# A change to a kernel

A Trainium2 kernel in Tile. Each change is traced through the code before it is run; then its result is given, and at the end why.

## The inputs

From the reference program:

~~~python
D_MODEL = 1024
BATCH = 1
SEQ = 256
DEPTH = 2
N_HEADS = 16
HEAD_DIM = D_MODEL // N_HEADS
CONV_WIDTH = 31
D_FF = ((8 * D_MODEL // 3) + 127) // 128 * 128
N_EXPERTS = 8
TOP_K = 2
Q_BLOCK = 128
EPS = 1e-6
N_A_LAYERS = (DEPTH + 1) // 2
N_B_LAYERS = DEPTH - N_A_LAYERS
N_DENSE = (DEPTH + 1) // 2
N_MOE = DEPTH // 2
FORGET_BIAS_MEAN = 2.0
N_MIXERS = 2
N_POOL_LAYERS = (DEPTH + 1) // 2
N_ATTN_LAYERS = DEPTH // 2
POOL_WINDOWS = (2, 4, 8, 16)
N_POOL_GROUPS = len(POOL_WINDOWS)
POOL_GC = D_MODEL // N_POOL_GROUPS
HEAD_DIM_2 = 64
N_HEADS_2 = D_MODEL // HEAD_DIM_2
N_KV_HEADS = 4
N_GROUPS = N_HEADS_2 // N_KV_HEADS
WINDOW = 128
BLOCK = 128
QKV_DIM = (N_HEADS_2 + 2 * N_KV_HEADS) * HEAD_DIM_2
D_FF_2 = 2816
CONV_W = 3
RMS_EPS = 1e-6
_drawn_inputs = setup_inputs
def setup_inputs(seed=0):
    out = dict(first_inputs(seed))
    for name, value in second_inputs(seed + 1).items():
        if name != "x":
            out[name + "_2"] = value
    return out
def setup_inputs(seed=0):
    import zlib
    import numpy as np
    out = dict(_drawn_inputs(seed))
    spreads = {}
    factors = {'pool_b_2': 2.817, 'attn_b_qkv_2': 4.136, 'ffn_conv_b_2': 3.291}
    for name, (base, spread) in spreads.items():
        noise = np.random.default_rng([zlib.crc32(name.encode()), seed]).standard_normal(out[name].shape)
        drawn = base * np.exp(spread * noise) if base else spread * noise
        out[name] = jnp.asarray(drawn.astype(out[name].dtype))
    for name, factor in factors.items():
        out[name] = (out[name] * factor).astype(out[name].dtype)
    return out
~~~

## The kernel

This version passes the check below. Parts that the changes do not touch are left out, as marked.

~~~python
import numpy as np
import concourse.bass as bass
import concourse.tile as tile
from concourse import mybir
F32 = mybir.dt.float32
F32R = mybir.dt.float32r
I32 = mybir.dt.int32
AF = mybir.ActivationFunctionType
ALU = mybir.AluOpType
AX = mybir.AxisListType
PSUM = bass.MemoryType.PSUM
P = 128
S = 256
# ... lines 14 to 21 left out
TAPS = 31
HEAD_SCALE = 0.125
# ... lines 24 to 27 left out
HIGH_BUFS = 4
LOW_BUFS = 3
VECS = ["gm0", "gf0", "gkv", "gm1", "gf1", "gfin", "hm0", "hf0", "hm1", "hf1", "hfin"]
# ... lines 31 to 33 left out
CONST_B = [("pb", 8), ("psc", 8), ("bq", 8), ("bk", 2), ("sink", 16),
# ... lines 35 to 52 left out
def unit_plan():
    u = []
    for p in range(4):
        u.append(("conv", "colm", "conv_w_in", 1024 + 256 * p))
        u.append(("conv", "colm", "conv_w_in", 256 * p))
    for p in range(4):
        u.append(("conv", "row", "conv_w_out", 256 * p))
    def ffn(ph, gate, up, g0, u0, down):
        for p in range(NP_FF):
            u.append((ph, "col", gate, g0 + 256 * p))
            u.append((ph, "col", up, u0 + 256 * p))
            if p > 1:
                u.append((ph, "row", down, 256 * (p - 2)))
        for p in (NP_FF - 2, NP_FF - 1):
            u.append((ph, "row", down, 256 * p))
    ffn("ffn", "gate", "up", 0, 0, "down")
    for p in range(4):
        u.append(("att", "col", "w_kvf", 256 * p))
    for what in ATT1:
        if what[0] == "q":
            u.append(("att", "col", "w_q", 256 * int(what[1])))
        elif what[0] == "v":
            u.append(("att", "half", "w_kvf", (4 * int(what[2]), 1024 + 512 * int(what[1]))))
        elif what[0] == "o" and what[-1] != "+":
            u.append(("att", "row", "w_o", 256 * int(what[1])))
    for e in range(NE):
        for c in range(5):
            for w in ("mgate", "mup"):
                for k0 in (0, 4):
                    u.append(("moe", "half", (w, e), (k0, 512 * c)))
            for r in range(2):
                u.append(("moe", "row", ("mdown", e), 512 * c + 256 * r))
        for k0 in (0, 4):
            u.append(("moe", "both", e, (k0, 2560)))
        u.append(("moe", "row", ("mdown", e), 2560))
    u.append(("pool", "pool", "pool", 0))
    ffn("ffa", "in0", "in0", FF, 0, "out0")
    u.append(("at2", "col", "qkv", 1024))
    for what in ATT2:
        if what[0] == "q":
            u.append(("at2", "colq", "qkv", int(what[1])))
        elif what[0] == "v":
            u.append(("at2", "col", "qkv", 1280))
        elif what[0] == "o" and what[-1] != "+":
            u.append(("at2", "rowq", "o2", int(what[1])))
    ffn("ffb", "in1", "in1", FF, 0, "out1")
    return u
PLAN = unit_plan()
def moe_unit(e, c, part):
    return e * EXP_UNITS + 6 * c + part
def moe_order():
    seq = [(e, c) for e in range(NE) for c in range(6)]
    out = []
    for i, (e, c) in enumerate(seq):
# ... lines 107 to 113 left out
BAND = -1
def consumption(phases):
    order = []
    base = {}
    for i, (ph, *_r) in enumerate(PLAN):
        base.setdefault(ph, i)
    for ph in ("conv", "ffn", "att", "moe", "pool", "ffa", "at2", "ffb"):
        if ph not in phases:
            continue
        idx = [i for i, r in enumerate(PLAN) if r[0] == ph]
        if ph == "moe":
            order += [base["moe"] + k for k in moe_order()]
        elif ph == "pool":
            order += [BAND] + idx
        else:
            order += idx
    return order, base
def pack_weights(I):
# ... lines 132 to 143 left out
    ws = np.empty((len(PLAN), P, 2048), np.float32)
    cols = np.concatenate([np.arange(64 * h, 64 * h + 64) for h in QPERM])
    for i, (_ph, kind, name, a) in enumerate(PLAN):
# ... lines 147 to 151 left out
        if kind == "both":
            k0, n0 = a
            for j, w in enumerate((src["mgate", name], src["mup", name])):
# ... lines 155 to 198 left out
def pack_consts(I):
# ... lines 200 to 207 left out
    c.update({
        "gm0": vec(I["mix_norm"][0]), "gf0": vec(I["ffn_norm"][0]), "gkv": vec(I["kv_norm"]),
        "gm1": vec(I["mix_norm"][1]), "gf1": vec(I["ffn_norm"][1]), "gfin": vec(I["final_norm"]),
# ... lines 211 to 216 left out
        "pb": vec(I["pool_b_2"][0]), "psc": vec(I["pool_scale_2"][0]),
# ... lines 218 to 227 left out
    a = np.concatenate([c[n] for n, _ in CONST_A], axis=1)
    b = np.concatenate([c[n] for n, _ in CONST_B], axis=1)
    late = np.concatenate([c[n] for n, _ in CONST_C] + [c["hrow"]], axis=1)
    return np.ascontiguousarray(a), np.ascontiguousarray(b), np.ascontiguousarray(late)
def pack(I):
    I = {k: np.asarray(v) for k, v in I.items()}
    ca, cb, cc = pack_consts(I)
    x = np.ascontiguousarray(I["x"][0].reshape(S, NT, P).transpose(2, 1, 0))
    return {"xt": x, "band": band_constants(), "ca": ca, "cb": cb, "cc": cc, "ws": pack_weights(I)}
class Stream:
    def __init__(self, nc, pools, ws, band, order, native):
        self.nc, self.ws, self.band, self.order, self.native = nc, ws, band, order, native
        self.rawp, self.hp, self.lp = pools
# ... lines 241 to 246 stand in the diff
            return
        t = room
        if t is None:
            t = self.rawp.tile([P, 2048], F32, name="raw")
        else:
            self.beyond.add(i)
        if self.order[i] < 0:
            self.nc.sync.dma_start(out=t[:, 0:BANDS[4]], in_=self.band)
        else:
            self.nc.sync.dma_start(out=t, in_=self.ws[self.order[i]])
        self.raw[i] = t
        self.nload += 1
    def load_halves(self, between):
        for i in range(2):
            self.raw[i] = self.rawp.tile([P, 2048], F32, name="raw")
        for m in range(2):
            for i in range(2):
                w = slice(1024 * m, 1024 * m + 1024)
                self.nc.sync.dma_start(out=self.raw[i][:, w], in_=self.ws[self.order[i], :, w])
# ... lines 266 to 268 left out
    def fill(self):
        while self.nload < len(self.order):
# ... lines 271 to 273 left out
                self.load(self.spare.pop(0))
            else:
                break
    def lend(self, tiles):
        self.spare, self.lent = list(tiles), True
        self.fill()
# ... lines 280 to 301 stand in the diff
            self.nl += 1
        self.fill()
    def cur(self, ahead=0):
        i = self.pos + ahead
        return (self.raw[i], None) if i in self.native else (self.hi[i], self.lo[i])
    def adv(self):
        i = self.pos
        if i in self.native:
            self.raw.pop(i)
        else:
            self.hi.pop(i)
            self.lo.pop(i)
        self.pos += 1
# ... lines 315 to 324 left out
class Builder:
    def __init__(self, tc, A, phases, ctx):
# ... lines 327 to 331 left out
        self.hp = ep(tc.tile_pool(name="hp", bufs=HIGH_BUFS))
        self.lp = ep(tc.tile_pool(name="lp", bufs=LOW_BUFS))
        self.b8 = ep(tc.tile_pool(name="b8", bufs=6))
        self.wk = ep(tc.tile_pool(name="wk", bufs=2))
        self.sm = ep(tc.tile_pool(name="sm", bufs=3))
# ... lines 337 to 340 left out
        self.ca = self.cp.tile([P, NA], F32, name="ca")
        self.cb = self.cp.tile([P, NB], F32, name="cb")
        nv = 8 * len(VECS)
        nc.sync.dma_start(out=self.ca[:, 0:nv], in_=A["ca"][:, 0:nv])
        for b in range(2):
            nc.sync.dma_start(out=self.x[:, 4 * b:4 * b + 4, :], in_=A["xt"][:, 4 * b:4 * b + 4, :])
# ... lines 347 to 352 stand in the diff
        self.ident = self.c("ident")
        self.one = self.c("one")
        self.identr = self.cp.tile([P, P], F32R, name="identr")
        self.cmaskr = self.cp.tile([P, P], F32R, name="cmaskr")
        self.dummy = self.cp.tile([P, 1], F32, name="dummy")
        nc.gpsimd.memset(self.dummy, 0.0)
# ... lines 359 to 361 left out
    def c(self, name, i=0, n=None):
        if name in OFF_A:
            t, (o, w) = self.ca, OFF_A[name]
        elif name in OFF_C:
            t, (o, w) = self.cc, OFF_C[name]
        else:
            t, (o, w) = self.cb, OFF_B[name]
        if n is None:
            return t[:, o:o + w]
        return t[:, o + i:o + i + n]
    def big(self, dt, name):
        return self.b8.tile([P, 2048], dt, name=name, tag="b8")
# ... lines 374 to 381 left out
    def unit_B(self, tag, xs):
        H, L = self.st.cur()
        ps = self.bank(tag)
        for m in range(2):
            o = ps[:, m * S:(m + 1) * S]
            for k in range(NT):
                w = slice(k * 256 + m * P, k * 256 + m * P + P)
                a = slice(k * S, (k + 1) * S)
                if L is None:
# ... lines 391 to 394 left out
    def acc_new(self):
        return [self.bank("acc") for _ in range(4)]
    def unit_down(self, acc, acts, first, last, tiles=range(NT)):
        units = [self.st.cur(i) for i in range(len(acts))]
        for j in tiles:
            o = acc[j // 2][:, (j % 2) * S:(j % 2 + 1) * S]
            for i, (xh, xl) in enumerate(acts):
                H, L = units[i]
                for m in range(2):
                    w = slice(m * 1024 + j * P, m * 1024 + j * P + P)
                    a = slice(m * S, (m + 1) * S)
                    self.mm3(o, H[:, w], L[:, w], xh[:, a], xl[:, a],
                             first and i == 0 and m == 0 and j % 2 == 0, last and i == len(acts) - 1 and m == 1)
    def unit_down_rows(self, acc, acts, last, ts=range(2)):
        units = [self.st.cur(i) for i in range(len(acts))]
        for t in ts:
            for q in range(2):
                for i, (xh, xl) in enumerate(acts):
                    H, L = units[i]
                    for m in range(2):
                        a = slice(m * S + t * P, m * S + t * P + P)
                        w = slice(m * 1024 + q * 512, m * 1024 + q * 512 + 512)
                        self.mm3(acc[2 * t + q], xh[:, a], xl[:, a], H[:, w], L[:, w], False,
# ... lines 418 to 423 left out
    def parts(self):
        t = self.wk.tile([P, 1024], F32R, name="parts", tag="y4", bufs=3)
        return t[:, 0:512], t[:, 512:1024]
    def split(self, src, h, l):
        self.nc.scalar.activation(out=h, in_=src, func=AF.Copy)
        self.nc.vector.tensor_tensor(out=l, in0=src, in1=h.bitcast(F32), op=ALU.subtract)
    def rows(self, t, b):
        return t[:, b * 512:(b + 1) * 512]
    def x2(self, b):
        return self.x[:, 2 * b:2 * b + 2, :].rearrange("p a s -> p (a s)")
# ... lines 434 to 444 left out
    def plus(self, t, u):
        self.nc.vector.tensor_tensor(out=t, in0=t, in1=u, op=ALU.add)
        return t
    def fold(self, t):
        return self.plus(t[:, 0:S], t[:, S:2 * S])
    def rstd(self, ss):
        v = self.sm.tile([P, 2], F32, name="v")
        self.nc.vector.tensor_scalar(v, ss, 1.0 / D, EPS, op0=ALU.mult, op1=ALU.add)
# ... lines 453 to 455 left out
    def rsqrt(self, v, n=2):
# ... lines 457 to 460 left out
        nc.vector.tensor_scalar(y.bitcast(I32), yi, -1, 0x5F3759DF, op0=ALU.mult, op1=ALU.add)
        for _ in range(3):
# ... lines 463 to 471 left out
    def newton(self, v, y, n):
# ... lines 473 to 478 left out
        nc.vector.scalar_tensor_tensor(y2, b, 1.5, y, op0=ALU.add, op1=ALU.mult)
# ... lines 480 to 482 left out
    def bcast_mm(self, r, tag):
        ps = self.bank(tag)
        for t in range(2):
            self.mm(ps[:, t * P:(t + 1) * P], r[:, t:t + 1].to_broadcast([P, P]), self.ident, True, True)
        return ps
    def bcast_out(self, ps, name="rb"):
        rb = self.wk.tile([P, S], F32, name=name, tag="rb")
        self.nc.scalar.activation(out=rb, in_=ps[:, :S], func=AF.Copy)
        return rb
    def rb2(self, rb):
        return rb[:, None, :].to_broadcast([P, 2, S])
    def v2(self, t):
        return t.rearrange("p (a s) -> p a s", a=2)
    def square(self, b):
        sq = self.wk.tile([P, 512], F32, name="sq", tag="w1", bufs=4)
        self.nc.scalar.activation(out=sq, in_=self.x2(b), func=AF.Square)
        return sq
    def gained_h(self, b, gain, xs):
        for j in (2 * b, 2 * b + 1):
            self.nc.scalar.activation(out=xs[0][:, j * S:(j + 1) * S], in_=self.x[:, j, :], func=AF.Copy,
                                      scale=self.c(gain, j, 1))
    def gained_l(self, b, gain, xs):
        for j in (2 * b, 2 * b + 1):
            w = slice(j * S, (j + 1) * S)
            self.nc.vector.scalar_tensor_tensor(xs[1][:, w], self.x[:, j, :], self.c(gain, j, 1),
                                                xs[0][:, w].bitcast(F32), op0=ALU.mult, op1=ALU.subtract)
    def added(self, acc, bias=None):
        def upd(b):
            if bias is None:
                self.nc.vector.tensor_tensor(out=self.x2(b), in0=self.x2(b), in1=acc[b], op=ALU.add)
                return
            for j in (2 * b, 2 * b + 1):
                self.nc.vector.scalar_tensor_tensor(
                    self.x[:, j, :], acc[b][:, (j % 2) * S:(j % 2 + 1) * S],
                    self.c(bias, j, 1), self.x[:, j, :], op0=ALU.add, op1=ALU.add)
        return upd
    def residual(self, upd, gain):
        xs = (self.big(F32R, "xh"), self.big(F32R, "xl")) if gain else None
        sqs = []
        for b in range(4):
            if upd is not None:
                upd(b)
# ... lines 525 to 528 left out
            if b > 1:
                self.plus(sqs[0], sqs[b - 1])
            sqs.append(self.square(b))
        if xs:
            self.gained_l(3, gain, xs)
        total = self.fold(self.plus(sqs[0], sqs[3]))
# ... lines 535 to 538 left out
    def conv(self):
        nc, st = self.nc, self.st
        W = TAPS - 1 + S
        xg = self.big(F32, "xg")
        self.table(AF.Sigmoid)
        sqs = []
        for b in range(4):
            sqs.append(self.square(b))
# ... lines 547 to 549 left out
            if b:
                self.plus(sqs[0], sqs[b])
        total = self.fold(sqs[0])
        xr = self.big(F32, "xr")
        cc = self.big(F32, "cc")
        def emit(fs, n=99):
            while fs and n:
# ... lines 557 to 563 left out
        def diag(p, k0):
            dg = self.big(F32, "dg")
            n = min(8, PE_TAPS[p] - k0)
            def one(k):
                for m in range(2):
                    i = m * n + k
                    nc.scalar.activation(out=dg[:, i * P:(i + 1) * P], in_=self.ident, func=AF.Copy,
                                         scale=self.c("cwdw", (2 * p + m) * TAPS + k0 + k, 1))
# ... lines 572 to 585 left out
        def glu(p, gps, aps, up, m):
            w = slice(m * S, (m + 1) * S)
# ... lines 588 to 594 left out
            nc.scalar.activation(out=t, in_=g, func=AF.Sigmoid, bias=self.c("cbin", 8 + 2 * p + m, 1))
            nc.vector.scalar_tensor_tensor(up[:, m * W + TAPS - 1:(m + 1) * W], a, self.c("cbin", 2 * p + m, 1), t,
                                           op0=ALU.add, op1=ALU.mult)
        def tap_act(p, up, i):
            k = PE_TAPS[p] + i
            d = self.rows(cc, p) if i == 0 else self.wk.tile([P, 512], F32, name="pr", tag=("sg", "us")[i % 2])
            for m in range(2):
                w = self.c("cwdw", (2 * p + m) * TAPS + k, 1)
                o, u = d[:, m * S:(m + 1) * S], up[:, m * W + k:m * W + k + S]
                if i == 0:
                    nc.scalar.activation(out=o, in_=u, func=AF.Identity, scale=w, bias=self.c("cbdw", 2 * p + m, 1))
                else:
                    nc.scalar.activation(out=o, in_=u, func=AF.Copy, scale=w)
            if i:
                nc.gpsimd.tensor_tensor(out=self.rows(cc, p), in0=self.rows(cc, p), in1=d, op=ALU.add)
            if i > 2 or p:
                emit(diags, 1)
        def tap(p, up, m, k):
# ... lines 613 to 617 left out
            else:
                nc.vector.scalar_tensor_tensor(o, u, w, o, op0=ALU.mult, op1=ALU.add)
        def taps_add(p, *banks):
            for ps in banks:
                nc.vector.tensor_tensor(out=self.rows(cc, p), in0=self.rows(cc, p), in1=ps, op=ALU.add)
# ... lines 623 to 633 left out
        def centre(b):
            nc.vector.tensor_tensor(out=self.v2(self.rows(cc, b)), in0=self.v2(self.rows(cc, b)),
                                    in1=self.rb2(mub), op=ALU.subtract)
        def squares(b):
            sq[b] = self.wk.tile([P, 512], F32, name="csq", tag="y4", bufs=3)
            nc.scalar.activation(out=sq[b], in_=self.rows(cc, b), func=AF.Square)
# ... lines 640 to 651 left out
        for p in range(4):
            gps, aps = self.bank("g"), self.bank("g")
            ups.append(padded())
            accs.append([self.bank("acc") for _ in range(2)])
            up = ups[p]
            if p == 0:
# ... lines 658 to 664 left out
                for b in range(4):
                    nc.vector.tensor_tensor(out=self.v2(self.rows(xr, b)), in0=self.v2(self.rows(xg, b)),
                                            in1=self.rb2(rb), op=ALU.mult)
# ... lines 668 to 714 left out
        for b in range(3):
            emit(left[1], 1)
            centre(b)
            squares(b)
# ... lines 719 to 722 left out
        for b in (1, 2):
            nc.gpsimd.tensor_tensor(out=sq[0], in0=sq[0], in1=sq[b], op=ALU.add)
        taps_add(3, lps)
        squares(3)
# ... lines 727 to 729 left out
        for col, t in ((0, self.rows(cc, 3)), (4, sq[3])):
            half = self.wk.tile([P, S], F32, name="half", tag="rb")
            nc.vector.tensor_tensor(out=half, in0=t[:, 0:S], in1=t[:, S:2 * S], op=ALU.add)
# ... lines 733 to 739 left out
        nc.vector.tensor_scalar(v, ss[:, 4:8:2], 1.0 / D, EPS, op0=ALU.mult, op1=ALU.add)
        d2 = self.sm.tile([P, 2], F32, name="dmu2")
        nc.vector.scalar_tensor_tensor(d2, d, -1.0, d, op0=ALU.mult, op1=ALU.mult)
        nc.vector.tensor_tensor(out=v, in0=v, in1=d2, op=ALU.add)
# ... lines 744 to 748 left out
        sh, sl = self.big(F32R, "sh"), self.big(F32R, "sl")
        def low(b):
            nc.vector.tensor_tensor(out=self.rows(sl, b), in0=self.rows(cc, b),
                                    in1=self.rows(sh, b).bitcast(F32), op=ALU.subtract)
        for b in range(4):
            w = self.v2(self.rows(cc, b))
            nc.vector.tensor_tensor(out=w, in0=w, in1=self.rb2(rb[:, 0:S]), op=ALU.mult)
            nc.vector.tensor_tensor(out=w, in0=w, in1=self.rb2(drb[:, 0:S]), op=ALU.subtract)
            for j in (2 * b, 2 * b + 1):
                o = cc[:, j * S:(j + 1) * S]
                nc.scalar.activation(out=o, in_=o, func=AF.Silu, scale=self.c("lng", j, 1),
                                     bias=self.c("lnb", j, 1))
            nc.scalar.activation(out=self.rows(sh, b), in_=self.rows(cc, b), func=AF.Copy)
# ... lines 762 to 777 left out
    def ffn(self, xs, total, conv=None, rows=None):
        nc, st = self.nc, self.st
        acc = None
        rb = None
        def scaled(ps, name):
            t = self.wk.tile([P, 512], F32, name=name)
            nc.vector.tensor_tensor(out=self.v2(t), in0=self.v2(ps), in1=self.rb2(rb), op=ALU.mult)
# ... lines 785 to 787 left out
        def convolved(ps, tile0, name):
# ... lines 789 to 794 left out
            for m in range(2):
                nc.scalar.activation(out=o[:, m * S:(m + 1) * S], in_=up[:, m * W:m * W + S], func=AF.Identity,
                                     scale=self.c(f"fw{conv}", 3 * (tile0 + m), 1),
                                     bias=self.c(f"fb{conv}", tile0 + m, 1))
# ... lines 799 to 861 left out
    def gates_f(self, xs, rb, wfh, wfl):
# ... lines 863 to 870 left out
        nc.vector.tensor_scalar(z, z, self.c("bf")[:16, :], None, op0=ALU.add)
        e = self.wk.tile([16, S], F32, name="fe", tag="w1", bufs=4)
        nc.scalar.activation(out=e, in_=z, func=AF.Abs)
        nc.scalar.activation(out=e, in_=e, func=AF.Exp, scale=-1.0)
        nc.scalar.activation(out=e, in_=e, func=AF.Ln, bias=1.0)
        nc.vector.scalar_tensor_tensor(z, z, 0.0, e, op0=ALU.min, op1=ALU.subtract)
# ... lines 877 to 905 left out
    def gates_rows(self, dram, pair):
        t = self.wk.tile([P, 512], F32, name="ck", tag=("us", "sg")[pair % 2])
        src = dram[2 * pair:2 * pair + 2, :].rearrange("h s -> (h s)")[None, :].to_broadcast([P, 512])
        self.nc.gpsimd.dma_start(out=t, in_=src)
        return t
    def att_scores(self, q, qo, kt, ko, g, bias, top, low, sinks=None):
        nc = self.nc
        w = (slice(0, P), slice(P, 384))
        ss, tops, dens = [], {}, {}
        def score(i):
            half = slice(64 * (i % 2), 64 * (i % 2) + 64)
# ... lines 917 to 920 left out
            ss.append(bias(4 * g + i, ps))
        def maxima(i):
            m = tops[i] = self.sm.tile([P, 2], F32, name="mx", bufs=4)
            for t in range(2):
                yield lambda t=t: nc.vector.tensor_reduce(out=m[:, t:t + 1], in_=ss[i][:, w[t]], op=ALU.max, axis=AX.X,
                                                          negate=sinks is None)
            def last():
                nm = m if sinks is None else top(4 * g + i, m)
                dens[i] = self.softmax_exp(ss[i], nm, None if sinks is None else sinks[:, 4 * g + i:4 * g + i + 1])
            yield last
        def quotients(i):
            d, es = dens[i]
            if es is not None:
                yield lambda: nc.vector.tensor_tensor(out=d, in0=d, in1=es, op=ALU.add)
# ... lines 935 to 940 left out
        for i in range(6):
# ... lines 942 to 947 left out
            while a or b:
# ... lines 949 to 953 left out
    def softmax_exp(self, s, nm, sink):
        nc = self.nc
        d = self.sm.tile([P, 2], F32, name="den", bufs=4)
        for t in range(2):
            w = slice(0, P) if t == 0 else slice(P, 384)
            nc.scalar.activation(out=s[:, w], in_=s[:, w], func=AF.Exp, bias=nm[:, t:t + 1],
                                 accum_out=d[:, t:t + 1])
        es = None
        if sink is not None:
            es = self.sm.tile([P, 2], F32, name="es", bufs=4)
            nc.scalar.activation(out=es, in_=nm, func=AF.Exp, bias=sink)
        return d, es
    def att_transpose(self, s, pt, tag):
# ... lines 967 to 971 left out
        nc.scalar.activation(out=pt, in_=ps[:, 0:384], func=AF.Copy)
    def att_values(self, pts, v, vo):
        ps = self.bank("g")
        for i in range(4):
            half = slice(64 * (i % 2), 64 * (i % 2) + 64)
# ... lines 977 to 982 left out
    def att1(self, upd):
        nc, st = self.nc, self.st
# ... lines 985 to 987 left out
        nc.scalar.activation(out=self.identr, in_=self.ident, func=AF.Copy)
        nc.scalar.activation(out=self.cmaskr, in_=self.c("cmask"), func=AF.Copy)
        kv, total = self.residual(upd, "gkv")
        kt = self.big(F32, "kt")
        v = self.big(F32, "v")
        v3 = v.rearrange("p (t n) -> p t n", t=2)
        mx = (self.big(F32R, "mxh"), self.big(F32R, "mxl"))
        pss = []
        for p in range(4):
            pss.append(self.unit_B("g", kv))
# ... lines 998 to 1020 left out
        def v_unit(c, half):
            if half == 0:
                vps[c] = [self.bank("acc") for _ in range(2)]
# ... lines 1024 to 1026 left out
            if half == 1:
                for t in range(2):
                    nc.scalar.activation(out=v3[:, t, 512 * c:512 * c + 512], in_=vps[c][t], func=AF.Copy,
                                         scale=r[:, t:t + 1])
        def q_unit(g, tag):
# ... lines 1032 to 1034 left out
            nc.vector.scalar_tensor_tensor(self.v2(q), self.v2(ps), HEAD_SCALE, self.rb2(rb),
                                           op0=ALU.mult, op1=ALU.mult)
            return q
        def bias(h, ps):
# ... lines 1039 to 1043 left out
            for t in range(2):
                w = slice(0, P) if t == 0 else slice(P, 384)
                nc.vector.scalar_tensor_tensor(s[:, w], ps[:, w], cq[:, 16 * t + h:16 * t + h + 1],
                                               c[:, o:o + P + t * P], op0=ALU.add, op1=ALU.subtract)
            return s
        def scores(g, q, low):
            out = self.att_scores(q, lambda i: (i // 2) * S, kt, lambda i: (2 * g + i // 2) * S, g, bias, None, low)
# ... lines 1051 to 1055 left out
    def att_core(self, order, q_unit, v_unit, scores, values):
        st = self.st
        q, ss, pts, os, acc = {}, {}, {}, {}, None
        for what in order:
# ... lines 1060 to 1064 left out
            elif what[0] == "q":
                q[g] = q_unit(g, "acc" if acc is None else "g")
# ... lines 1067 to 1073 left out
            elif what[0] == "t":
                pts[g] = []
                for i in range(4):
                    if i % 2 == 0:
                        pair = self.wk.tile([P, 768], F32, name="pt", tag="y4", bufs=3)
                    pt = pair[:, 384 * (i % 2):384 * (i % 2) + 384]
                    self.att_transpose(ss[g][i], pt, "acc" if acc is None else "g")
                    pts[g].append(pt)
# ... lines 1082 to 1084 left out
            else:
                if acc is None:
# ... lines 1087 to 1093 left out
    def ahead(self):
        if not self.loaded:
            self.st.lend([self.big(F32, "ahead") for _ in range(2)])
        self.loaded = True
    def router(self, upd, gather_start):
        nc = self.nc
        self.ahead()
        hh, hl = self.big(F32R, "hh"), self.big(F32R, "hl")
        rw = self.sm.tile([P, 64], F32, name="rwg", bufs=1)
        nc.vector.tensor_tensor(out=rw.rearrange("p (j e) -> p j e", j=8),
                                in0=self.c("rw").rearrange("p (j e) -> p j e", j=8),
                                in1=self.c("gf1")[:, :, None].to_broadcast([P, 8, 8]), op=ALU.mult)
# ... lines 1106 to 1109 left out
        for b in range(4):
            q = b // 2
            if upd is not None:
                upd(b)
# ... lines 1114 to 1133 left out
        nc.vector.tensor_scalar(v, ss[:, 0:2], 1.0 / D, EPS, op0=ALU.mult, op1=ALU.add)
        nc.vector.scalar_tensor_tensor(v, ss[:, 2:4], 1.0 / D, v, op0=ALU.mult, op1=ALU.add)
        r = self.rsqrt(v)
        lg = self.sm.tile([P, 16], F32, name="lg", bufs=1)
        for t in range(2):
            nc.vector.scalar_tensor_tensor(lg[:, 8 * t:8 * t + 8], lps[:, 8 * t:8 * t + 8], r[:, t:t + 1],
                                           self.c("rb"), op0=ALU.mult, op1=ALU.add)
        def rows(q, t):
            return slice(1024 * t + 512 * q, 1024 * t + 512 * q + 512)
        for q in range(2):
            for t in range(2):
                nc.scalar.activation(out=hh[:, rows(q, t)], in_=hps[t, q], func=AF.Copy, scale=r[:, t:t + 1])
        def low(q):
            for t in range(2):
                w = rows(q, t)
                nc.vector.scalar_tensor_tensor(hl[:, w], hps[t, q], r[:, t:t + 1], hh[:, w].bitcast(F32),
                                               op0=ALU.mult, op1=ALU.subtract)
# ... lines 1151 to 1157 left out
        others, own = l3[:, :, None, :].to_broadcast([P, 2, 8, 8]), l3[:, :, :, None].to_broadcast([P, 2, 8, 8])
        nc.vector.tensor_tensor(out=m8(c1), in0=others, in1=own, op=ALU.is_equal)
        nc.vector.tensor_tensor(out=m8(c2), in0=others, in1=own, op=ALU.is_gt)
        nc.vector.tensor_tensor(out=c1, in0=c1, in1=self.c("lt8"), op=ALU.mult)
        nc.vector.tensor_tensor(out=c1, in0=c1, in1=c2, op=ALU.add)
        nc.vector.tensor_reduce(out=rank.rearrange("p (t a) -> p t a", t=2), in_=m8(c1), op=ALU.add, axis=AX.X)
# ... lines 1164 to 1175 left out
        pos = self.sm.tile([P, 16], F32, name="pos", bufs=1)
        nc.vector.tensor_copy(out=pos, in_=pps[:, 0:16])
        gather_start(0, sel, pos)
# ... lines 1179 to 1183 left out
        def gates():
            for t in range(2):
# ... lines 1186 to 1189 left out
                nc.scalar.activation(out=ex, in_=l, func=AF.Exp, bias=nm)
# ... lines 1191 to 1196 left out
        return hh, hl, sel, gate, pos, gates
    def moe(self, upd):
        nc, st = self.nc, self.st
        iota = self.c("iota")
        xg = {}
        def gather_start(p, sel, pos):
            m = self.wk.tile([P, 512], F32R, name="selm", tag="us")
            for t in range(2):
                for i in range(2):
                    e = 8 * t + 2 * p + i
                    nc.vector.tensor_scalar(m[:, t * S + i * P:t * S + i * P + P], iota, pos[:, e:e + 1],
                                            sel[:, e:e + 1], op0=ALU.is_equal, op1=ALU.mult)
            xg[p] = (self.big(F32R, "xgh"), self.big(F32R, "xgl"), m)
# ... lines 1210 to 1217 left out
        def gather_out(p, b, ps):
            h, l, _m = xg[p]
            for jj in range(2):
                j = 2 * b + jj
                w, o, g = slice(j * S, (j + 1) * S), ps[:, jj * S:(jj + 1) * S], self.c("gf1", j, 1)
                nc.scalar.activation(out=h[:, w], in_=o, func=AF.Copy, scale=g)
                nc.vector.scalar_tensor_tensor(l[:, w], o, g, h[:, w].bitcast(F32), op0=ALU.mult, op1=ALU.subtract)
# ... lines 1225 to 1228 left out
        def gates_pos(e):
            sg = self.wk.tile([P, S], F32, name="sgt", tag="w1", bufs=4)
            for t in range(2):
                c = 8 * t + e
                nc.vector.tensor_scalar(sg[:, t * P:(t + 1) * P], iota, pos[:, c:c + 1], gate[:, c:c + 1],
                                        op0=ALU.is_equal, op1=ALU.mult)
            return sg
        def gates_T(sg):
# ... lines 1237 to 1241 left out
            nc.scalar.activation(out=sg, in_=ps[:, :S], func=AF.Copy, accum_out=g)
            nc.vector.tensor_scalar(o, ps[:, :S], 0.0, None, op0=ALU.is_gt)
            return o, g
        def outputs(yps, g):
            h = self.wk.tile([P, 1024], F32R, name="yh", tag="y4", bufs=3)
            ls = []
            for q in range(2):
                w = slice(512 * q, 512 * q + 512)
                l = self.wk.tile([P, 512], F32R, name="yl", tag="w1", bufs=4)
                nc.scalar.activation(out=h[:, w], in_=yps[q], func=AF.Copy, scale=g)
                nc.vector.scalar_tensor_tensor(l, yps[q], g, h[:, w].bitcast(F32), op0=ALU.mult, op1=ALU.subtract)
                ls.append(l)
# ... lines 1254 to 1263 left out
        def scatter(y, selT):
            for b in range(4):
                self.plus(self.x2(b), scatter_mm(y, selT, b))
        def unit_rows(ps, xh, xl, e):
            for u in range(2):
                H, L = st.cur()
                for k in range(4):
                    kk = u * 4 + k
                    a = slice(kk * S + (e % 2) * P, kk * S + (e % 2) * P + P)
                    w = slice(k * 512, (k + 1) * 512)
                    self.mm3(ps, xh[:, a], xl[:, a], H[:, w], L[:, w], kk == 0, kk == NT - 1)
# ... lines 1275 to 1278 left out
        hh, hl, sel, gate, pos, gates = self.router(upd, gather_start)
        for q in range(2):
            ps = [self.bank("acc") for _ in range(2)]
# ... lines 1282 to 1292 left out
        def down(ah, al, e, c, ahead=True):
            nonlocal yps
            if c == 0:
                yps = [self.bank("acc") for _ in range(2)]
            nm = 4 if c < 5 else 2
            for u in range(nm // 2):
                H, L = st.cur()
                for mm in range(2):
                    m = 2 * u + mm
                    a = slice(m * P, (m + 1) * P)
                    first = c == 0 and m == 0
                    last = c == 5 and m == nm - 1
                    for q in range(2):
                        w = slice(mm * 1024 + q * 512, mm * 1024 + q * 512 + 512)
                        self.mm3(yps[q], ah[:, a], al[:, a], H[:, w], L[:, w], first, last)
                if ahead:
# ... lines 1309 to 1314 stand in the diff
            ps = self.bank("acc")
            for m in range(n // P):
                nc.tensor.transpose(ps[:, m * P:(m + 1) * P], a[:, m * P:(m + 1) * P], self.ident)
            h, l = self.parts()
            self.split(ps[:, :n], h[:, :n], l[:, :n])
            return h, l
        sgT = {}
        for i, (e, c) in enumerate(seq):
            n = 512 if c < 5 else 256
            xh, xl, _m = xg[e // 2]
            gps = self.bank("g")
            unit_rows(gps, xh, xl, e)
            g = self.wk.tile([P, 512], F32, name="gs")
            nc.scalar.activation(out=g[:, :n], in_=gps[:, :n], func=AF.Silu)
            if act is not None:
                ah, al = transposed(*act)
            st.h()
            while todo:
# ... lines 1333 to 1340 left out
            if e + 1 < NE:
                if e % 2 == 1:
                    if c == 0:
                        gather_start(e // 2 + 1, sel, pos)
                    if 1 <= c <= 4:
                        gather_step(e // 2 + 1, c - 1)
            if c < 5:
                ups = self.bank("g")
                unit_rows(ups, xh, xl, e)
# ... lines 1350 to 1356 left out
            if act is not None:
                down(ah, al, *seq[i - 1], ahead=i < len(seq) - 1)
            else:
                gates()
                self.pool_begin()
                self.pos2 = self.sm.tile([P, 16], F32, name="pos2", bufs=1)
                nc.vector.tensor_scalar(self.pos2, pos, -float(P), None, op0=ALU.add)
                self.most = nc.values_load(self.cnt[0:1, 8:9], min_val=0, max_val=S)
# ... lines 1365 to 1372 stand in the diff
    def last_scatter(self, mm):
        pss = {}
        def begin(b):
            pss[b] = mm(b)
        def upd(b):
            if b not in pss:
                begin(b)
            self.plus(self.x2(b), pss[b])
        upd.begin = begin
        return upd
    def overflow(self, hh, hl, sel, gate, pos):
        nc, tc, ws = self.nc, self.tc, self.A["ws"]
        iota = self.c("iota")
        pos2 = self.pos2
        ci = self.cnt
        base = self.base["moe"]
        def expert(e):
            m = self.wk.tile([P, S], F32R, name="selm", tag="us")
            sg = self.wk.tile([P, S], F32, name="sgt", tag="w1", bufs=4)
            for t in range(2):
                pc = pos2[:, bass.ds(e + 8 * t, 1)]
                nc.vector.tensor_scalar(m[:, t * P:(t + 1) * P], iota, pc, sel[:, bass.ds(e + 8 * t, 1)],
                                        op0=ALU.is_equal, op1=ALU.mult)
                nc.vector.tensor_scalar(sg[:, t * P:(t + 1) * P], iota, pc, gate[:, bass.ds(e + 8 * t, 1)],
                                        op0=ALU.is_equal, op1=ALU.mult)
            xg = self.wk.tile([P, 1024], F32, name="xg2", tag="y4", bufs=3)
# ... lines 1399 to 1410 left out
                    nc.vector.tensor_scalar(xg[:, j * P:(j + 1) * P], ps[:, i * P:(i + 1) * P],
                                            self.c("gf1", j, 1), None, op0=ALU.mult)
            ps = self.bank("acc")
            for t in range(2):
                nc.tensor.transpose(ps[:, t * P:(t + 1) * P], sg[:, t * P:(t + 1) * P], self.ident)
            sgT = self.wk.tile([P, S], F32, name="sgT", tag="rb")
            nc.vector.tensor_copy(out=sgT, in_=ps[:, :S])
            yps = [self.bank("acc") for _ in range(2)]
            def unit(c, part):
                w = self.big(F32, "ow")
                src = ws[bass.ds(e * EXP_UNITS + (base + 6 * c + part), 1), :, :].rearrange("o p n -> (o p) n")
                nc.sync.dma_start(out=w, in_=src)
                return w
            for c in range(6):
                n = 512 if c < 5 else 256
                res = []
                for which in range(2 if c < 5 else 1):
                    ps = self.bank("g")
                    for u in range(2):
# ... lines 1430 to 1434 left out
                    res.append(ps)
# ... lines 1436 to 1451 left out
            y = self.wk.tile([P, 1024], F32, name="y", tag="y4", bufs=3)
            for q in range(2):
                nc.vector.tensor_copy(out=y[:, 512 * q:512 * q + 512], in_=yps[q])
            for b in range(4):
# ... lines 1456 to 1459 left out
                nc.vector.tensor_tensor(out=self.x2(b), in0=self.x2(b), in1=ps, op=ALU.add)
        with tc.If(self.most > P):
# ... lines 1462 to 1465 left out
    def pool_begin(self):
        nc = self.nc
        self.gg = self.sm.tile([P, 8], F32, name="gg", bufs=1)
        self.og = self.sm.tile([P, 16], F32, name="og", bufs=1)
        self.pbs = self.sm.tile([P, 8], F32, name="pbs", bufs=1)
        nc.vector.tensor_tensor(out=self.gg, in0=self.c("gfin"), in1=self.c("hm0"), op=ALU.mult)
        nc.vector.tensor_tensor(out=self.pbs, in0=self.c("pb"), in1=self.c("psc"), op=ALU.mult)
        og = self.og.rearrange("p (j c) -> p j c", c=2)
        nc.vector.tensor_copy(out=og[:, :, 0], in_=self.one[:, 0:8])
        nc.vector.tensor_tensor(out=og[:, :, 1], in0=self.c("gfin"), in1=self.c("gfin"), op=ALU.mult)
    def pool(self, upd0):
        nc, st = self.nc, self.st
        if not hasattr(self, "gg"):
# ... lines 1479 to 1481 left out
        xh, xl = self.big(F32R, "xh"), self.big(F32R, "xl")
        ss = self.bank("acc")
        zps, sqs = [], []
        def squares(b):
            for m in range(2):
                j = 2 * b + m
                for t in range(2):
                    self.mm(ss[:, 2 * t:2 * t + 2], sqs[b][:, m * S + t * P:m * S + t * P + P],
                            self.og[:, 2 * j:2 * j + 2], j + t == 0, j == NT - 1)
        def mixed(b):
            ps = self.bank("g")
            for t in range(2):
                for k in range(2):
                    a = slice((2 * b + k) * S + t * P, (2 * b + k) * S + t * P + P)
# ... lines 1496 to 1539 stand in the diff
            ps = self.bank("acc")
            c, n = BANDS[b], P + (2 << b)
            for m in range(2):
                f = 2 * b * S + m * P
                self.mm(ps[:, m * S:m * S + n], z[:, f:f + P], band[:, c:c + n], m == 0, False)
                self.mm(ps[:, m * S + P:(m + 1) * S], z[:, f + S:f + S + P], band[:, c + n:c + n + P], False, True)
# ... lines 1546 to 1569 stand in the diff
        nc, st = self.nc, self.st
        self.cc = self.big(F32, "cc")
        nc.sync.dma_start(out=self.cc[:, 0:NC], in_=self.A["cc"][:, 0:NC])
        xs, total = self.residual(upd, "hm1")
        kt = self.big(F32, "kt")
        v = self.big(F32, "v")
# ... lines 1576 to 1583 left out
        def bcast():
            rb.append(self.bcast(r))
            self.scaled_rows(ps, kt[:, 0:512], rb[0])
            for m in range(2):
                o = kt[:, m * S:(m + 1) * S]
                nc.scalar.activation(out=o, in_=o, func=AF.Identity, bias=self.c("bk", m, 1))
        def v_unit():
# ... lines 1591 to 1594 left out
            for t in range(2):
                nc.vector.scalar_tensor_tensor(v3[:, t, :], ps[:, t * S:(t + 1) * S], r[:, t:t + 1], self.c("bv"),
                                               op0=ALU.mult, op1=ALU.add)
        def q_unit(u, tag):
# ... lines 1599 to 1604 left out
            for m in range(2):
                o = q[:, m * S:(m + 1) * S]
                nc.scalar.activation(out=o, in_=o, func=AF.Identity, bias=bq8[:, 2 * u + m:2 * u + m + 1],
                                     scale=HEAD_SCALE)
# ... lines 1609 to 1611 left out
        def bias(i, ps):
# ... lines 1613 to 1615 left out
            nc.vector.scalar_tensor_tensor(s, dist, -slope, ps[:, 0:384], op0=ALU.mult, op1=ALU.add)
# ... lines 1617 to 1621 left out
        return self.att_core(ATT2, q_unit, v_unit, lambda g, q, low: self.att_scores(
            q, lambda i: (i // 2) * S, kt, lambda i: (g // 2) * S, g, bias, top, low, sinks),
            lambda g: (v3, lambda i: (2 * (g // 2) + i % 2) * 64))
    def final_begin(self):
        self.hrow = self.big(F32, "hrow")
        self.nc.gpsimd.dma_start(out=self.hrow[:, 0:D], in_=self.A["cc"][:, NC:NC + D])
    def final(self, t, acc):
# ... lines 1629 to 1636 left out
        nc.vector.tensor_scalar(v, ss[:, 0:1].to_broadcast([P, 2]), 1.0 / D, EPS, op0=ALU.mult, op1=ALU.add)
        nc.vector.scalar_tensor_tensor(v, ss[:, 1:2].to_broadcast([P, 2]), 1.0 / D, v, op0=ALU.mult, op1=ALU.add)
# ... lines 1639 to 1644 left out
    def run(self):
        st, ph = self.st, self.phases
# ... lines 1647 to 1649 left out
        upd = None
        if "conv" in ph:
            upd = self.added(self.conv(), "cbo")
        if "ffn" in ph:
            upd = self.added(self.ffn(*self.residual(upd, "gf0")))
        if "att" in ph:
            upd = self.added(self.att1(upd))
        if "moe" in ph:
            upd = self.moe(upd)
        if "pool" in ph:
            upd = self.pool(upd)
        if "ffa" in ph:
            upd = self.added(self.ffn(*self.residual(upd, "hf0"), 0))
        if "at2" in ph:
            upd = self.added(self.att2(upd))
        if "ffb" in ph:
            parts = self.residual(upd, "hf1")
# ... lines 1667 to 1669 left out
        if upd is not None:
            for b in range(4):
                upd(b)
# ... lines 1673 to 1686 left out
~~~

## The check

Each version is built for the chip and then run in the instruction-level simulator with its race detector on. The run must end, and the outputs must be finite and agree with the reference within bounds. A version can fail by a data race, a semaphore race, a deadlock, NaN or inf, wrong values, a read of memory that it has not written, or a refusal by the build. The simulator fills memory that was never written with NaN and refuses most reads of bytes that still belong to an earlier tile. Tile gives a tile its slot at its first write; tiles of one tag take their slots in the order in which the code first writes them, while other ready work may be reordered; a deadlock over slots is found when the kernel is built. The race detector takes semaphore waits and drains, with what follows from them, as order. Queue order serves between TensorE's matmuls and transposes, except in the row-tile case below; on another engine it does not order a compute instruction's write after an earlier compute instruction's read, whatever the distance. It also counts as data races, when nothing orders them, two engines on one PSUM bank and 32-partition quadrant, reads included; two matmuls from different row tiles of one tiling mode into one bank and quadrant; and two Pool instructions in which different Q7 cores both read or both write the same 16 partitions, the cores being counted from each operand's start partition. A wait on an engine's compute instruction covers its earlier compute instructions. Most reads of SBUF or PSUM bytes last written under another tensor's name are refused, padding included.

## Change 1, to the kernel above

~~~diff
--- before.py
+++ after.py
@@ -241,6 +241,7 @@
         self.raw, self.hi, self.lo = {}, {}, {}
         self.nload = self.nh = self.nl = self.pos = 0
         self.beyond, self.spare, self.lent = set(), [], False
+        self.rooms, self.over = {}, 0
     def load(self, room=None):
         i = self.nload
         if i >= len(self.order):
@@ -280,22 +281,24 @@
     def back(self):
         self.spare, self.lent = [], False
     def h(self, most=9):
-        while most and self.nh < min(len(self.order), self.pos + HIGH_BUFS):
+        while most and self.nh < min(len(self.order), self.pos + HIGH_BUFS + self.over):
             i = self.nh
             if i not in self.native:
                 if i not in self.raw:
                     break
                 most -= 1
-                self.hi[i] = self.hp.tile([P, 2048], F32R, name="wh")
+                own = self.rooms.get(i)
+                self.hi[i] = own() if own else self.hp.tile([P, 2048], F32R, name="wh")
                 self.nc.scalar.activation(out=self.hi[i], in_=self.raw[i], func=AF.Copy)
             self.nh += 1
     def l(self, most=9):
-        while most and self.nl < min(self.nh, self.pos + LOW_BUFS):
+        while most and self.nl < min(self.nh, self.pos + LOW_BUFS + self.over):
             i = self.nl
             if i not in self.native:
                 most -= 1
                 raw = self.raw.pop(i)
-                t = self.lo[i] = self.lp.tile([P, 2048], F32R, name="wl")
+                own = self.rooms.get(i)
+                t = self.lo[i] = own() if own else self.lp.tile([P, 2048], F32R, name="wl")
                 self.nc.vector.tensor_tensor(out=t, in0=raw, in1=self.hi[i].bitcast(F32), op=ALU.subtract)
                 if self.lent and i in self.beyond:
                     self.spare.append(raw)
@@ -347,6 +350,9 @@
         order, self.base = consumption(phases)
         native = {i for i, o in enumerate(order) if o == BAND or PLAN[o][2] == "conv_w_in"}
         self.st = Stream(nc, (self.rawp, self.hp, self.lp), A["ws"], A["band"], order, native)
+        for i, o in enumerate(order):
+            if o != BAND and PLAN[o][1] == "pool":
+                self.st.rooms[i] = lambda: self.big(F32R, "pw")
         self.st.load_halves(lambda: nc.sync.dma_start(out=self.ca[:, nv:NA], in_=A["ca"][:, nv:NA]))
         self.st.fill()
         nc.sync.dma_start(out=self.cb, in_=A["cb"])
@@ -1309,6 +1315,10 @@
                     st.done()
                 else:
                     st.adv()
+                    if u == 0 and c < 5:
+                        st.over = 1
+                        st.h(1)
+                        st.l(1)
             if c == 5:
                 todo.append((outputs(yps, sgT[e][1]), sgT[e][0]))
         def transposed(a, n):
@@ -1365,8 +1375,8 @@
             act = (a, n)
         ah, al = transposed(*act)
         st.h(1)
+        st.l(1)
         down(ah, al, *seq[-1], ahead=False)
-        st.l(1)
         self.overflow(hh, hl, sel, gate, pos)
         y, w = todo.pop()
         return self.last_scatter(lambda b: scatter_mm(y, w, b))
@@ -1496,44 +1506,46 @@
                     w = slice((2 * b + k) * 256, (2 * b + k) * 256 + 256)
                     self.mm3(ps[:, t * S:(t + 1) * S], xh[:, a], xl[:, a], H[:, w], L[:, w], k == 0, k == 1)
             zps.append(ps)
+        def lows(b):
+            for j in (2 * b, 2 * b + 1):
+                w = slice(j * S, (j + 1) * S)
+                nc.vector.scalar_tensor_tensor(xl[:, w], self.x[:, j, :], self.gg[:, j:j + 1],
+                                               xh[:, w].bitcast(F32), op0=ALU.mult, op1=ALU.subtract)
+        st.over = 2
+        if upd0 is not None:
+            for i in range(3):
+                upd0.begin(i)
+        for b in range(4):
+            if upd0 is not None:
+                upd0(b)
+            for j in (2 * b, 2 * b + 1):
+                nc.scalar.activation(out=xh[:, j * S:(j + 1) * S], in_=self.x[:, j, :], func=AF.Copy,
+                                     scale=self.gg[:, j:j + 1])
+            sqs.append(self.square(b))
+            if b:
+                lows(b - 1)
+            squares(b)
+            if b == 0 and upd0 is not None:
+                upd0.begin(3)
+            if b == 1:
+                mixed(0)
+        lows(3)
         st.h(1)
-        for b in range(5):
-            if b < 4:
-                if upd0 is not None:
-                    for i in ((0, 1, 2), (), (3,), ())[b]:
-                        upd0.begin(i)
-                    upd0(b)
-                sqs.append(self.square(b))
-                for j in (2 * b, 2 * b + 1):
-                    nc.scalar.activation(out=xh[:, j * S:(j + 1) * S], in_=self.x[:, j, :], func=AF.Copy,
-                                         scale=self.gg[:, j:j + 1])
-            if b == 3:
-                st.l(1)
-            if b:
-                for j in (2 * b - 2, 2 * b - 1):
-                    w = slice(j * S, (j + 1) * S)
-                    nc.vector.scalar_tensor_tensor(xl[:, w], self.x[:, j, :], self.gg[:, j:j + 1],
-                                                   xh[:, w].bitcast(F32), op0=ALU.mult, op1=ALU.subtract)
-                for j in (2 * b - 2, 2 * b - 1):
-                    nc.scalar.activation(out=self.x[:, j, :], in_=self.x[:, j, :], func=AF.Copy,
-                                         scale=self.c("gfin", j, 1))
-                squares(b - 1)
-                if b < 4:
-                    mixed(b - 1)
-        st.h(1)
+        st.l(1)
         v = self.sm.tile([P, 4], F32, name="vv")
         nc.vector.tensor_scalar(v[:, 0:2], ss[:, 0:4:2], 1.0 / D, EPS, op0=ALU.mult, op1=ALU.add)
         nc.vector.tensor_scalar(v[:, 2:4], ss[:, 1:4:2], 1.0 / D, None, op0=ALU.mult)
         nc.vector.scalar_tensor_tensor(v[:, 2:4], v[:, 0:2], EPS, v[:, 2:4], op0=ALU.mult, op1=ALU.add)
         r = self.rsqrt(v, 4)
-        mixed(3)
+        for b in (1, 2, 3):
+            mixed(b)
         z = self.big(F32, "z")
         outs = []
         rps = self.bcast_mm(r, "acc")
         for b in range(4):
             for t in range(2):
                 o, i = z[:, (2 * b + t) * S:(2 * b + t + 1) * S], zps[b][:, t * S:(t + 1) * S]
-                if b == 2:
+                if t:
                     nc.vector.tensor_scalar(o, i, r[:, 2 + t:3 + t], None, op0=ALU.mult)
                 else:
                     nc.scalar.activation(out=o, in_=i, func=AF.Copy, scale=r[:, 2 + t:3 + t])
@@ -1546,24 +1558,28 @@
             outs.append(ps)
             if b == 1:
                 rb1 = self.bcast_out(rps)
+        st.over = 0
         st.adv()
         st.adv()
-        def normed(b):
-            w = self.x[:, 2 * b:2 * b + 2, :]
-            engine = nc.vector if b < 2 else nc.gpsimd
-            engine.tensor_tensor(out=w, in0=w, in1=self.rb2(rb1), op=ALU.mult)
-            for j in (2 * b, 2 * b + 1):
-                w, p = self.x[:, j, :], self.pbs[:, j:j + 1]
-                if b < 2:
-                    nc.vector.tensor_scalar(w, w, p, None, op0=ALU.add)
-                else:
-                    nc.gpsimd.tensor_tensor(out=w, in0=w, in1=p.to_broadcast([P, S]), op=ALU.add)
-        def upd(b):
+        mix = {}
+        def mixer(b):
+            mix[b] = self.wk.tile([P, 512], F32, name="mix", tag="y4", bufs=3)
             for m in range(2):
                 j = 2 * b + m
-                nc.vector.scalar_tensor_tensor(self.x[:, j, :], outs[b][:, m * S:(m + 1) * S],
-                                               self.c("psc", j, 1), self.x[:, j, :], op0=ALU.mult, op1=ALU.add)
-        for b in range(4):
+                nc.scalar.activation(out=mix[b][:, m * S:(m + 1) * S], in_=outs[b][:, m * S:(m + 1) * S],
+                                     func=AF.Identity, scale=self.c("psc", j, 1), bias=self.pbs[:, j:j + 1])
+        def normed(b):
+            for j in (2 * b, 2 * b + 1):
+                nc.vector.scalar_tensor_tensor(self.x[:, j, :], self.x[:, j, :], self.c("gfin", j, 1), rb1,
+                                               op0=ALU.mult, op1=ALU.mult)
+        def upd(b):
+            if b < 3:
+                mixer(b + 1)
+            self.plus(self.x2(b), mix[b])
+            if b < 2:
+                normed(b + 2)
+        mixer(0)
+        for b in range(2):
             normed(b)
         return upd
     def att2(self, upd):
~~~

### Trace

1. The hunks, in order.
- Stream init: new `rooms`, `over`.
- `h`, `l`: windows grow by `over`; a unit in `rooms` takes its high and low tiles from `own()`, not `hp`/`lp`.
- Builder: the pool unit's room is `self.big(F32R, "pw")`, tag `b8`, 6 slots.
- `down`: after `st.adv()`, for `u == 0 and c < 5`, `over = 1`, `h(1)`, `l(1)`.
- End of `moe`: `st.l(1)` moves ahead of the last `down`.
- `pool` loop: `begin(3)` moves to b = 0, `mixed(1)` and `mixed(2)` move behind `rsqrt`, the `gfin` scaling of `x` goes; tags `acc`, `g`, `w1`.
- `z` evacuation: engine chosen by `t`, not `b`; banks `zps[b]`.
- `pool` tail: new `mix` tiles (`y4`, 3 slots), new `normed` and `upd`, GpSimd work removed.

2. Stream counters. The new lines sit in the `else` of `if ahead`. `ahead=i < len(seq) - 1` is false only for `down(7, 4)`; the final `down(7, 5)` has c = 5 and skips them. `moe_order` and `done` are partly left out. Let D be the first unit of `down(7, 4)`; `down` consumes D, D+1, then D+2 for (7, 5), and `consumption` appends BAND at D+3, pool at D+4, `ffa` from D+5. The old code ran no `l` between D and the last `down`, so nl ≥ D+3 at pos = D, and the windows give nh ≤ D+4.
- pos D+1, over 1: `h` limit D+6, splits D+4 into `pw`. `l` limit min(D+5, D+5): skips native D+3, splits D+4 into a second `pw`.
- pos D+2: `h(1)` limit D+7 gives D+5; `l(1)` limit D+6 gives D+5.
- `pool`, pos D+3, over 2: `h(1)` and `l(1)` give D+6.
- `over = 0`, two `adv`: pos D+5, nh = nl = D+7.

Is the pool unit split before `pool` fetches `H, L` (fetch lines left out)? Yes; if its raw tile were missing at D+1, `h` breaks, `l` is capped by `nh`, and the pair at pos D+2 splits it.

3. Does `over` overcommit `hp` (4) or `lp` (3)? At D+1 both hold D+1 and D+2; at D+2 they hold D+2 and D+5; in `pool` D+5 and D+6. The peak is two or three, counting D while its matmuls drain. Every call made under `over` > 0 on the printed lines is limited to one unit.

4. `b8` count. Mid-`moe`, `hh`, `hl` and two `xg` pairs fill all 6, so the two `ahead` tiles cannot still be held. At the first `pw` write: `hh`, `hl`, `xg[3]` (2) are at most live; `xg[2]` was last read for expert 5. With two `pw` the count is 6, and their slots do not wait on later work. `xg[3]` is last read by `unit_rows` of (7, 5), before `overflow`. Inside the `If`: `hh`, `hl`, two `pw`, leaving 2 slots for `ow`, against 4 before. The printed loop runs `for u in range(2)` per bank, so two suffice if each unit is loaded and consumed there; lines 1430 to 1451 are left out. In `pool`: `pw` ×2, `xh`, `xl`, `z` = 5. The next `residual` takes its `xh`, `xl` once `mixed(3)` has released four. No cycle appears.

5. Writers of `pw`. `activation(out=self.hi[i], in_=self.raw[i], func=AF.Copy)` and the `subtract` each write all 2048 columns under the name `pw`, in F32R from ScalarE and VectorE in SBUF, before `mixed` reads up to column (2·3+1)·256+256 = 2048. In range and written.

6. PSUM slots. `acc_new` needs 4 `acc`, the four `zps` need 4 `g`, and there are 8 banks, so 4 each. The tag used in `scatter_mm` is left out; both cases follow.
- `acc`: `begin(0..2)` take 3 (`yps` was drained by `outputs`). `upd0(0)` frees the first; `squares(0)` first writes `ss`; `begin(3)` makes pss1, pss2, `ss`, pss3 = 4.
- `g`: pss0 to pss3 = 4; `mixed(0)` takes pss0's slot, freed at b = 0; `mixed(1..3)` follow `upd0(3)`.

Later, `ss` is released by the `v` lines, `rps` plus outs 0 to 2 make 4, and out 3 takes `rps`'s slot after `bcast_out(rps)` at b = 1.

7. Loop trips. b = 0: `upd0(0)`, `xh` columns 0:512, `sq0`, `squares(0)`. b = 1: `xh` 512:1024, `lows(0)` writes `xl` 0:512, then `mixed(0)` reads `a` within 0:512. b = 3: `lows(2)`; `lows(3)` follows the loop, ahead of `mixed(1..3)`. `squares` keeps the order j = 0..7 with start only at `j + t == 0`. The Trainium skill, PSUM — Partial Sum Buffer, states that a first matmul clears the written-bits of its own bank only, so `begin(3)` and `mixed(0)` leave the open `ss` group alone. In `w1` the second `yl` is live until `begin(3)`, which now comes two trips earlier and frees it sooner.

8. Bank sharing. For each b, ScalarE reads `zps[b][:, 0:256]` and VectorE reads `zps[b][:, 256:512]`: one bank, all four quadrants, no data link. The same page warns that two readers on disjoint columns of a bank collide. Is anything ordering them? Both accesses are to the one tile `ps = self.bank("g")`, and Tile serialises any same-bank pair of two engines within a tensor. The VectorE form has one PSUM tensor input and an SBUF pointer scalar `r[:, 3:4]`, which is legal. The pair is ordered.

9. Values. Old: x·gfin, ·rb1, +pbs, +outs·psc. New: `normed` gives (x·gfin)·rb1; `mixer` gives outs·psc + pbs, as an activation computes func(scale·in + bias); `plus` adds them. `square`, `xh` and `lows` read unscaled `x` in both versions, since the old scaling came after all three. Order: `normed(0)`, `normed(1)` up front, `normed(2)` in `upd(0)`, `normed(3)` in `upd(1)`, each once and before its `plus`. Shapes are [128, 256] for `x[:, j, :]` and `rb1`, [128, 512] for `x2(b)` and `mix[b]`. Equal up to rounding.

10. `mix`. `outs[b]` half m is covered by columns m·256 to m·256+n (n from 130 to 144) and m·256+128 to (m+1)·256, so `mixer` reads written PSUM only. Slots: mix0, mix1 in `upd(0)`, mix2 in `upd(1)`, mix3 in `upd(2)` after `plus` released mix0; `yh` went with `begin(3)`. `rb1` stays live to `upd(1)`, and the printed `residual` takes no `rb` tile. The removed GpSimd block carried no hand-written wait; the in-place writes of `normed` after `lows` and `square` get their waits from the access history of `x`.

11. Weighing. No fault follows from the printed lines. The riskiest new access is the ScalarE and VectorE pair on `zps[b]`, closed by both slices belonging to the single tile from `ps = self.bank("g")`. Second is the margin of two `b8` slots for `ow`, where a shortfall would be a deadlock found at build. The forecast is a pass.

Verdict before the run: it passes the check (chance of passing: 85 in 100).

### Result

The version deadlocked.

~~~text
DeadlockException: Deadlock detected!
Tile ow_10656 (needed by I-10571, BassTileConditionalBlock from kernel.py::1471) is waiting for a slot of tag 'b8' of pool 'b8' (bufs=6); only 4 of that tag's slots are held (by hh_4476, hl_4477, pw_10522, pw_10524), but this control-flow block can't start until as many are free as its body uses.
If the tiles on a line above must be live at the same time, raise bufs= for their tag or give some of them another tag.
  line 1699, in kernel: with _tile.TileContext(nc) as tc:
~~~

## Trying a fix

Step 4 counted exactly these slots and step 11 named a shortfall for `ow`: `hh`, `hl` and two `pw` hold 4 of the 6 `b8` slots, so the conditional block finds 2 free, fewer than its body uses. A repair must keep `pw` off `b8`; steps 2 and 3 leave `hp` and `lp` room.

~~~diff
--- before.py
+++ after.py
@@ -351,7 +351,4 @@
         native = {i for i, o in enumerate(order) if o == BAND or PLAN[o][2] == "conv_w_in"}
         self.st = Stream(nc, (self.rawp, self.hp, self.lp), A["ws"], A["band"], order, native)
-        for i, o in enumerate(order):
-            if o != BAND and PLAN[o][1] == "pool":
-                self.st.rooms[i] = lambda: self.big(F32R, "pw")
         self.st.load_halves(lambda: nc.sync.dma_start(out=self.ca[:, nv:NA], in_=A["ca"][:, nv:NA]))
         self.st.fill()
~~~

Only `hh` and `hl` then hold `b8` slots at the block, so 4 are free, as before the change. The pool unit D+4 goes to `hp` and `lp`: D+1, D+2, D+4, then D+2, D+4, D+5, then D+4, D+5, D+6. That is three, filling `lp` without a spare and leaving one in `hp`; each new split takes a slot whose matmuls are already written. The unrun pool tail could hide a second fault, but its counts look sound. Chance of passing: 86 in 100.

The patched version passed the check.

The run confirms that with the pool unit in `hp` and `lp` the block starts and no second fault shows in the simulator; the patched version was not run on a chip. The patch cures the fault. The number of `b8` slots that the block's body uses is not printed: the message shows that it is more than two, and the passing run that four free ones serve. Keeping `pw` off `b8` is not the only possible repair, as the try has it. The patch gives up the pool unit's own `b8` room, while the splits ahead of `overflow` and in `pool` stay. `rooms` is now always empty, so the `own()` branches in `h` and `l` are dead code.

## Why change 1 failed

The deciding rule is the message's: a control-flow block starts once as many slots of a tag are free as its body uses beyond those that the body's own live tiles already hold. The new `pw` tiles are written before `self.overflow` and last read by `mixed` in `pool`, behind the block, so block and release wait for each other. Before the change the pool unit was split into `hp` and `lp`, which left the block the four `b8` slots that `hh` and `hl` do not hold.

On a chip. The build stops while the instructions are being ordered, so no program exists and nothing reaches a chip.

The trace in hindsight. Step 4 reached the place and counted correctly: "leaving 2 slots for `ow`, against 4 before". It then added "two suffice if each unit is loaded and consumed there", but two do not suffice even so: by that rule the block waits until as many are free as its body uses beyond those that its own live tiles already hold. The printed code gave the warning: `self.big(F32, "ow")` sits inside `unit`, called for the body under `tc.If`, which is scheduled as one discrete unit. With the margin halved and the body's use not printed, the step should have stayed open. Step 11 named this deadlock but ranked it below the `zps[b]` pair, which the patched version keeps unchanged.

Step 4's last sentence, "No cycle appears", is false.

To carry over. When a change makes tiles of a tag live across a `tc.If`, subtract all tiles of that tag that are live across it, old and new, from `bufs` and compare the rest with the slots of that tag that the body uses beyond those that these tiles hold, all of which must be free at entry; where that number is not printed, leave the question open.
